# A change to a kernel

A Trainium2 kernel in Tile for eight cores. Each change is traced through the code before it is run; then its result is given, and at the end why.

## The inputs

From the reference program:

~~~python
D_MODEL = 1024
BATCH = 1
SEQ = 512
DEPTH = 2
CHUNK = 64
Q_BLOCK = 128
CONV_K = 4
EPS = 1e-6
GLA_HEADS = 4
GLA_DK = 64
GLA_DV = 128
GLA_QK = GLA_HEADS * GLA_DK
GLA_WIDTH = GLA_HEADS * GLA_DV
GLA_GATE_RANK = 16
GLA_GATE_TEMP = 16.0
DIFF_HEADS = 4
DIFF_DH = 64
DIFF_DV = 2 * DIFF_DH
DIFF_QK = DIFF_HEADS * 2 * DIFF_DH
DIFF_WIDTH = DIFF_HEADS * DIFF_DV
MIX_WIDTH = GLA_WIDTH + DIFF_WIDTH
GLA_CONV_WIDTH = 2 * GLA_QK + GLA_WIDTH
SPLIT_SIZES = (GLA_QK, GLA_QK, GLA_WIDTH, GLA_GATE_RANK, GLA_WIDTH,
               DIFF_QK, DIFF_QK, DIFF_WIDTH, DIFF_WIDTH)
IN_WIDTH = 2 * GLA_QK + 2 * GLA_WIDTH + GLA_GATE_RANK + 2 * DIFF_QK + 2 * DIFF_WIDTH
DEPTH_2 = 1
CHUNK_2 = 128
A_WIDTH = D_MODEL
A_HEADS = 8
A_HEAD_DIM = A_WIDTH // A_HEADS
B_WIDTH = D_MODEL
B_GROUPS = 16
B_GROUP_DIM = B_WIDTH // B_GROUPS
CONV_WIDTH = 3
D_FF = ((8 * D_MODEL // 3 + 127) // 128) * 128
N_IN = 2 * A_WIDTH + 3 * B_WIDTH + 2 * D_MODEL
_drawn_inputs = setup_float32
def setup_float32(seed=0):
    out = dict(first_inputs(seed))
    for name, value in second_inputs(seed + 1).items():
        if name != "x":
            out[name + "_2"] = value
    return out
def setup_float32(seed=0):
    import zlib
    import numpy as np
    out = dict(_drawn_inputs(seed))
    spreads = {}
    factors = {'norm_g': 7.128,
     'w_gk': 3.165,
     'b_gk': 8.0,
     'gla_norm_g': 8.0,
     'qn_g': 8.0,
     'kn_g': 8.0,
     'lam_q1': 5.909,
     'lam_k1': 4.574,
     'lam_q2': 4.798,
     'lam_k2': 6.183,
     'diff_norm_g': 8.0,
     'sgu_norm_2': 200.0,
     'sgu_b_2': 200.0,
     'ffn2_norm_2': 83.912,
     'ffn1_norm_2': 8.0,
     'ffn1_w_in_2': 2.867,
     'ffn1_w_out_2': 2.875,
     'mix_norm_2': 5.925}
    for name, (base, spread) in spreads.items():
        noise = np.random.default_rng([zlib.crc32(name.encode()), seed]).standard_normal(out[name].shape)
        drawn = base * np.exp(spread * noise) if base else spread * noise
        out[name] = __import__('jax').numpy.asarray(drawn.astype(out[name].dtype))
    for name, factor in factors.items():
        out[name] = (out[name] * factor).astype(out[name].dtype)
    return out
def setup_inputs():
    return {k: jnp.asarray(v).astype(jnp.bfloat16) for k, v in setup_float32(0).items()}
~~~

## The kernel

This version passes the check below. Parts that the changes do not touch are left out, as marked.

~~~python
import math
import concourse.bass as bass
from concourse import mybir
from concourse.masks import make_identity
AF = mybir.ActivationFunctionType
ALU = mybir.AluOpType
AX = mybir.AxisListType
F32, BF, F16 = mybir.dt.float32, mybir.dt.bfloat16, mybir.dt.float16
G8 = [list(range(8))]
ALL = ("core_a", "core_b", "hbm")
T = 512
SC1 = 1.0 / 16.0
H = 256
GC = 0.044715
GS = 1.5957691216057308 * GC
SC2 = 1.0 / 256.0
EPS = 1e-6
LAM_INIT = [0.8 - 0.6 * math.exp(-0.3 * l) for l in range(2)]
def input_shard_spec():
    return {
        "norm_g": (None, ALL),
        "w_out": (None, None, ALL),
        "ffn1_norm_2": (None, ALL),
        "mix_norm_2": (None, ALL),
        "ffn2_norm_2": (None, ALL),
        "final_norm_2": (ALL,),
# ... lines 27 to 39 left out
    def __init__(self, slots, w=0.12, wp=0.12):
        self.free = {}
        self.w, self.wp = w, wp
        self.slots = {k: [0.0] * n for k, n in slots.items()}
        self.chains = []
        self.seq = 0
    def add(self, prio, gen, t=0.0):
# ... lines 47 to 99 left out
            self.free[eng] = end + (0.6 if eng == "X" else 0.0)
            for a in rel:
                self.slots[a].append(end + 0.2)
            self.step(c, end + 0.2)
def O(eng, dur, fn, acq=None, rel=None):
    return (eng, dur, fn, acq or "", rel or "")
def kernel(tc, ins, outs):
    nc = tc.nc
# ... lines 108 to 117 stand in the diff
    ):
        uid = [0]
        def sb(shape, dt=F32, tag=None, bufs=1):
            uid[0] += 1
            nm = f"{tag or 't'}_{uid[0]}"
            return pool.tile(shape, dt, name=nm, tag=tag or nm, bufs=bufs)
        def tmpf(tag, shape=(128, H), dt=F32, bufs=2):
            return sb(list(shape), dt, tag=tag, bufs=bufs)
        def psA(shape=(128, 512), dt=F32):
            uid[0] += 1
            return pp.tile(list(shape), dt, name=f"pa{uid[0]}", tag="A", bufs=5)
        def psB(shape=(128, 512), dt=F32):
            uid[0] += 1
            return pp.tile(list(shape), dt, name=f"pb{uid[0]}", tag="B", bufs=3)
        def hsl(h):
            return slice(H * h, H * h + H)
        GA = "R p f -> S p R f"
        GR = "R p f -> S (R p) f"
        A2A = "R p S f -> S p R f"
        def xchg(*items):
            with tc.collective(replica_groups=G8, shared_outs=[o for o, _, _ in items], sems=len(items)) as cc:
                incs = []
                for n, (o, i, kind) in enumerate(items):
                    kw = dict(rearrange=kind) if kind == A2A else dict(repeat=kind)
# ... lines 142 to 149 stand in the diff
                out=rowsA[3 * l : 3 * l + 3, :],
# ... lines 151 to 170 stand in the diff
        make_identity(nc, idb[:])
        id16 = sb([128, 128], F16)
        DVE.tensor_copy(id16[:], idb[:])
        ones_b = sb([128, 128], BF)
        DVE.memset(ones_b[:], 1.0)
        cst = sb([128, 4], F32)
        DVE.memset(cst[:, 0:1], EPS * SC1 * SC1)
# ... lines 178 to 183 stand in the diff
        POOL.memset(blk[:], 0.0)
        POOL.memset(blk[0:64, 0:64], 1.0)
        POOL.memset(blk[64:128, 64:128], 1.0)
        blkf = sb([128, 128], F32)
        POOL.tensor_copy(blkf[:], blk[:])
        scm = sb([128, H], F32)
        POOL.memset(scm[:], 1.0)
        POOL.memset(scm[:].rearrange("p (n c) -> p n c", c=64)[:, :, 0:1], 0.0)
        arow = sb([1, 128], BF)
        POOL.memset(arow[:], 0.0)
        POOL.memset(arow[:, 0:64], 1.0)
        nrow = sb([1, 64], BF)
        POOL.memset(nrow[:], -1e30)
        upad = [sb([128, T + 3], F16) for _ in range(2)]
        for u in upad:
            POOL.memset(u[:, 0:3], 0.0)
# ... lines 200 to 205 stand in the diff
        DVE.tensor_copy(colC0[:], pc0[:, 0:8])
        cc0 = sb([128, 8], F32)
        DVE.tensor_scalar(cc0[:], colC0[:], -44.0, None, op0=ALU.max)
        def sigm(dst, src, scale=-1.0):
            ACT.activation(dst, src, AF.Exp, scale=scale)
            ACT.activation(dst, dst, AF.Ln, bias=1.0)
            ACT.activation(dst, dst, AF.Exp, scale=-1.0)
# ... lines 213 to 217 left out
        DVE.tensor_tensor(cv[:, :, 1], cact[:], cv[:, :, 0], op=ALU.subtract)
        pA = psB([128, 16], BF)
        PE.transpose(pA[:, 0:8], rowsA[:], idb[0:8, 0:8])
# ... lines 221 to 224 left out
        sh16 = sb([128, 2], F16)
        adat = sb([128, 2], F32)
        def ada(l, j):
            pm = psB([128, 2])
            for k in range(8):
                PE.matmul(pm[:], wada[l][:, k, j, :], cv[:, k, :], start=(k == 0), stop=(k == 7))
            DVE.tensor_copy(adat[:], pm[:])
            DVE.scalar_tensor_tensor(
                mod[:, l, j : j + 1],
                adat[:, 0:1],
                adat[:, 1:2],
                colA[:, 3 * l + j : 3 * l + j + 1],
                op0=ALU.add,
                op1=ALU.add,
            )
            if j == 1:
                DVE.tensor_scalar(
                    gs[:, l : l + 1], mod[:, l, 1:2], 1.0, 1.0 if l == 0 else SC1, op0=ALU.add, op1=ALU.mult
                )
                DVE.tensor_tensor(gs[:, l : l + 1], gs[:, l : l + 1], colA[:, 6 + l : 7 + l], op=ALU.mult)
            if j == 0:
                DVE.tensor_copy(sh16[:, l : l + 1], mod[:, l, 0:1])
        ada(0, 1)
        gsall = sb([128, 8, 1], F32)
        shall = [sb([128, 8, 1], F16) for _ in range(2)]
        xchg((gsall[:], gs[:, 0:1], GA))
        win = [sb([128, 8, 512], BF, tag=f"W{i}") for i in range(2)]
        gate(win[0][0:1, 0, 0:1])
        def load_win(l):
            offs = [
                (0, 64, hd * 64 + isd * 1552 + hxd * 64),
                (64, 64, hd * 64 + isd * 1360 + hxd * 64 + 256),
                (128, 128, hd * 128 + isd * 1552 + 512),
                (256, 128, isd * 1552 + hxd * 128 + 1024),
                (384, 128, hd * 128 + isd * 2048 + 1040),
            ]
            for c0, n, off in offs:
                SP.dma_start(
                    out=win[l][:, :, c0 : c0 + n],
# ... lines 264 to 294 stand in the diff
        load_ada(1, 2)
        wo = [sb([128, 8, 128], BF) for _ in range(2)]
        def load_wo(l):
            SP.dma_start(out=wo[l][:], in_=ins["w_out"][l].rearrange("(k p) c -> p k c", p=128))
# ... lines 299 to 337 stand in the diff
        bias_ps = psB([128, 4])
        rB = None
        for t in range(4):
            cs = slice(128 * t, 128 * t + 128)
            p = psA()
            for k in range(8):
                PE.matmul(p[:], whi[:, k, cs], xall[:, k, :], start=(k == 0), stop=(k == 7 and t >= 2))
# ... lines 345 to 350 stand in the diff
                ln0 = sb([128, T], F32, tag="w5")
# ... lines 352 to 358 stand in the diff
                            bias_ps[:, u : u + 1],
                            win[0][:, k, 128 * u : 128 * u + 128],
                            shall[0][:, k, :],
                            start=(k == 0),
                            stop=(k == 7),
# ... lines 364 to 417 stand in the diff
            yield O("ACT", 0.52, lambda: ACT.activation(buf, buf, AF.Exp, scale=-1.0))
        def c_tail(ps_o, zt, zbias, zs, gcol, osc, og, evo, evz, evdone):
            yield evo
            sq = tmpf("sq", dt=BF)
            yield O("ACT", 0.3, lambda: ACT.activation(sq[:], ps_o, AF.Square, scale=osc))
            p = [None]
            def mm():
                p[0] = psB([128, H])
# ... lines 426 to 429 left out
            yield O("DVE", 0.4, lambda: DVE.scalar_tensor_tensor(zsg[:], zt, zbias, zs, op0=ALU.add, op1=ALU.mult))
            ln = tmpf("w1")
            yield O(
                "ACT",
                0.36,
                lambda: ACT.activation(ln[:], p[0][:], AF.Ln, scale=1.0 / 128.0, bias=cst[:, 2:3]),
# ... lines 436 to 438 left out
            yield O("ACT", 0.31, lambda: ACT.activation(ln[:], ln[:], AF.Exp, scale=-0.5))
# ... lines 440 to 444 left out
            t = yield O("DVE", 0.34, lambda: DVE.tensor_tensor(og, ps_o, zsg[:], op=ALU.mult))
            evdone.t = t
        Sst = sb([64, 8, 128], F32, tag="wlo")
        qT = [sb([128, T], F32, tag="dq0"), sb([128, T], F16, tag="dq1")]
        kT = [sb([128, T], F32, tag="dk0"), sb([128, T], F16, tag="dk1")]
        vTs = sb([128, 4, 128], F16, tag="dvT")
        zsA = sb([128, T], F32, tag="zs")
        qvA = sb([128, 2, T], F16, tag="gqv2")
        kvA = sb([128, 4, 192], F16, tag="gkv")
        avA = sb([128, 8], F32, tag="gav")
        prT = [sb([128, 4, 2, T], F16, tag="xtok") for _ in range(1)][0]
# ... lines 456 to 458 left out
        def gla_states(S, h, evkv, evo, po):
            yield evkv
            pu = []
            def um():
                for _ in range(2):
                    pu.append(psB([64, 2, 128]))
# ... lines 465 to 470 left out
            S16 = sb([64, 4, 128], F16, tag="gS16", bufs=2)
            evs = [Ev() for _ in range(4)]
            def rd(n):
                yield evs[n]
                g = 4 * h + n
                yield O("ACT", 0.2, lambda: ACT.activation(S16[:, n, :], Sst[:, g, :], AF.Copy))
# ... lines 477 to 502 left out
        def gla1(l, tmp, bias, og):
            S = Sched({"B": 2, "U": 1})
            evkd, evqv, evdf, evkv = Ev(), Ev(), Ev(), Ev()
            def g_gate():
                gl = sb([16, T], F16, tag="gl")
                yield O("DVE", 0.3, lambda: DVE.tensor_scalar(gl[:], tmp[2][0:16, :], bias[0:16, 2:3], None, op0=ALU.add))
                py = psA()
                yield O("PE", 0.3, lambda: PE.matmul(py[:], nwgk[:, l, :], gl[:], start=True, stop=True))
                y = sb([128, T], F32, tag="w2")
                yield O(
                    "DVE",
                    0.66,
                    lambda: DVE.tensor_scalar(y[:], py[:], nbgk[:, l : l + 1], 40.0, op0=ALU.add, op1=ALU.min),
                )
                yield O("ACT", 0.52, lambda: ACT.activation(y[:], y[:], AF.Exp))
                yield O("ACT", 0.52, lambda: ACT.activation(y[:], y[:], AF.Ln, bias=1.0))
                sp = sb([128, T], F32, tag="w3")
                yield O(
                    "DVE",
                    0.66,
                    lambda: DVE.scalar_tensor_tensor(
                        sp[:], py[:], nbgk[:, l : l + 1], y[:], op0=ALU.add, op1=ALU.max
                    ),
                )
                cs = sb([128, T], F32, tag="w4")
                for h in range(2):
                    yield O(
                        "DVE",
                        0.58,
                        lambda: DVE.tensor_tensor_scan(
                            cs[:, hsl(h)], scm[:], sp[:, hsl(h)], 0.0, op0=ALU.mult, op1=ALU.add
                        ),
                    )
                cs3 = cs[:].rearrange("p (n c) -> p n c", c=64)
                yield O(
                    "DVE",
                    0.6,
                    lambda: DVE.tensor_tensor(
                        df[64:128], cs3[64:128], cs3[64:128, :, 63:64].to_broadcast([64, 8, 64]), op=ALU.subtract
                    ),
                )
                evdf.t = yield O(
                    "ACT", 0.52, lambda: ACT.activation(df[64:128], df[64:128], AF.Exp, scale=1.0 / 16.0)
                )
                yield O(
                    "ACT", 0.1, lambda: ACT.activation(avA[0:64, :], cs3[0:64, :, 63], AF.Exp, scale=-1.0 / 16.0)
                )
            df = sb([128, 8, 64], F32, tag="w5")
            pqv = [psA() for _ in range(2)]
            sg = sb([128, 2, T], F32, tag="gsg")
            evc = [Ev(), Ev()]
            def g_conv(t):
                yield O(
                    "DVE",
                    0.4,
                    lambda: DVE.tensor_scalar(upad[t][:, 3 : 3 + T], tmp[t][:], bias[:, t : t + 1], None, op0=ALU.add),
# ... lines 559 to 565 left out
                yield O("DVE", 0.6, lambda: DVE.tensor_scalar(sg[:, t, :], pqv[t][:], -44.0, None, op0=ALU.max))
                yield from c_sigm(sg[:, t, :])
                evc[t].t = yield O(
                    "DVE", 0.6, lambda: DVE.tensor_tensor(qvA[:, t, :], pqv[t][:], sg[:, t, :], op=ALU.mult)
# ... lines 570 to 590 left out
                evkv.t = yield O("DVE", 0.45, lambda: DVE.tensor_copy(kvA[:], pT[0][:]), None, "B")
# ... lines 592 to 613 left out
        def gla2(l, tmp, bias, og):
            S = Sched({"B": 2, "U": 1})
# ... lines 616 to 629 left out
        def diff_one(i, m, n, evp, l):
# ... lines 631 to 643 left out
            evp.t = yield O(
                "ACT",
                0.25 + n / 1200.0,
                lambda: ACT.activation(
# ... lines 648 to 650 left out
                    bias=nmA[:, i, m : m + 1],
# ... lines 652 to 662 left out
                "DVE", 0.08, lambda: DVE.tensor_tensor(rc[:, 1:2], rc[:, 1:2], nlam[:, l : l + 1], op=ALU.mult)
# ... lines 664 to 698 left out
        def diff1(l, tmp, bias, og):
            S = Sched({"A": 4, "B": 2})
# ... lines 701 to 703 left out
            DVE.tensor_tensor(b2[:], bias[:, 0:1], gqk[:, l : l + 1], op=ALU.mult)
            evq = [Ev(), Ev()]
            evqk = Ev()
            def g_norm(t):
                sq = sb([128, T], sdt, tag=f"w{2+t}")
                yield O("ACT", 0.62, lambda: ACT.activation(sq[:], tmp[t][:], AF.Square, bias=bias[:, t : t + 1]))
                p = [None]
                def mm():
                    p[0] = psB()
# ... lines 713 to 715 left out
                yield O(
                    "ACT",
                    0.57,
                    lambda: ACT.activation(rr[:], p[0][:], AF.Ln, scale=1.0 / 64.0, bias=cst[:, 2:3]),
# ... lines 720 to 722 left out
                yield O("ACT", 0.52, lambda: ACT.activation(rr[:], rr[:], AF.Exp, scale=-0.5))
                if t == 0:
                    evq[0].t = yield O("DVE", 0.6, lambda: DVE.tensor_tensor(q[:], t2[:], rr[:], op=ALU.mult))
                else:
                    evq[1].t = yield O(
                        "DVE",
                        0.66,
                        lambda: DVE.scalar_tensor_tensor(
                            k[:], tmp[1][:], bias[:, 1:2], rr[:], op0=ALU.add, op1=ALU.mult
# ... lines 732 to 736 left out
            def g_q2():
                yield O(
                    "DVE",
                    0.45,
                    lambda: DVE.tensor_scalar(t2[:], tmp[0][:], gqk[:, l : l + 1], b2[:], op0=ALU.mult, op1=ALU.add),
                )
            def g_v():
                v16 = sb([128, T], F16, tag="gkd")
                yield O("DVE", 0.4, lambda: DVE.tensor_scalar(v16[:], tmp[2][:], bias[:, 2:3], None, op0=ALU.add))
                pT = [None]
                def tr():
                    pT[0] = psB([128, 4, 128], F16)
                    for c in range(4):
                        PE.transpose(pT[0][:, c, :], v16[:, 128 * c : 128 * c + 128], id16[:])
                yield O("PE", 0.4, tr, "B")
                yield O("DVE", 0.34, lambda: DVE.tensor_copy(vTs[:], pT[0][:]), None, "B")
            evz = Ev()
            def g_z():
                yield O(
                    "DVE",
                    0.4,
                    lambda: DVE.tensor_scalar(zsA[:], tmp[3][:], bias[:, 3:4], -44.0, op0=ALU.add, op1=ALU.max),
# ... lines 759 to 763 left out
            po = psB([128, H])
# ... lines 765 to 770 left out
            evp = [[Ev(), Ev()] for _ in range(4)]
# ... lines 772 to 777 left out
            S.add(
                1, c_tail(po[:], tmp[3][:, hs_], bias[:, 3:4], zsA[:, hs_], zg[:, l : l + 1], 1.0, og, evo, evz, evd)
            )
            S.run()
        def diff2(l, tmp, bias, og):
            S = Sched({"B": 2})
            z, evo, evd = Ev(), Ev(), Ev()
            z.t = 0.0
            po = psA([128, H])
# ... lines 787 to 790 left out
            S.add(
                3, c_tail(po[:], tmp[3][:, hs_], bias[:, 3:4], zsA[:, hs_], zg[:, l : l + 1], 1.0, og, evo, z, evd)
            )
            S.run()
        def arm(l, h, tmp, bias):
            og = sb([128, H], F16, tag="og", bufs=2)
            with tc.If(pid < 4) as cmp:
                (gla1, gla2)[h](l, tmp, bias, og[:])
            with cmp.Else():
                (diff1, diff2)[h](l, tmp, bias, og[:])
            return og
        def new_hs(dt=F16):
            return sb([128, 8, H], dt, tag="hs", bufs=5)
        fw1 = [sb([128, 8, 704], BF, tag=("Wf", "W1")[i]) for i in range(2)]
        fw2 = [sb([128, 3, 1024], BF, tag=("Va", "xall")[i]) for i in range(2)]
        wm = sb([128, 8, 7, 128], BF)
        wpr_t = sb([128, 3, 8, 128], BF, tag="whi")
        wpr = [wpr_t[:, i] for i in range(3)]
        def ffn_pieces(i):
            w = ins[f"ffn{i+1}_w_in_2"][0]
            w2 = ins[f"ffn{i+1}_w_out_2"][0]
            def p1(kh, gu):
                d = fw1[i][:, 4 * kh : 4 * kh + 4, 352 * gu : 352 * gu + 352]
                return d, lambda: SP.dma_start(
                    out=d,
                    in_=w[512 * kh : 512 * kh + 512, bass.ds(pid * 352 + 2816 * gu, 352)].rearrange(
                        "(k p) c -> p k c", p=128
                    ),
                )
            def p2(k):
                if k < 2:
                    return fw2[i][:, k, :], lambda: SP.dma_start(out=fw2[i][:, k, :], in_=w2[128 * k : 128 * k + 128, :])
                return fw2[i][0:96, 2, :], lambda: SP.dma_start(out=fw2[i][0:96, 2, :], in_=w2[256:352, :])
            return [p1(kh, gu) for kh in range(2) for gu in range(2)] + [p2(k) for k in range(3)]
        def load_wm(j):
            SP.dma_start(
# ... lines 827 to 832 stand in the diff
        ada(1, 2)
        pX = psB([128, 512], BF)
        for c in range(4):
            PE.transpose(pX[:, 128 * c : 128 * c + 128], xo[:, c, :], idb[:])
# ... lines 837 to 850 stand in the diff
        S = Sched({"A": 5, "B": 3, "X": 1})
        def c_send(h, x32, gcol, D, prio):
            xs = tmpf("xs", dt=F16)
            D["evx"], D["evs"] = Ev(), Ev()
            yield O("DVE", 0.26, lambda: DVE.tensor_scalar(xs[:], x32[:], gcol, None, op0=ALU.mult))
            sq = tmpf("sqx", dt=BF)
            r = sb([1, H], F32, tag="ssr", bufs=2)
            def ssq():
                p = [None]
                def mm():
                    p[0] = psB([1, H])
                    PE.matmul(p[0][:], ones_b[:, 0:1], sq[:], start=True, stop=True)
                yield O("PE", 0.15, mm, "B")
                yield O("DVE", 0.33, lambda: DVE.tensor_copy(r[:], p[0][:]), None, "B")
            yield O("ACT", 0.31, lambda: ACT.activation(sq[:], x32[:], AF.Square))
            yield from ssq()
            def ex():
                D["hs"] = new_hs()
                D["ss"] = sb([8, H], F32, tag="ssall", bufs=2)
                xchg((D["hs"][:], xs[:], GA), (D["ss"][:], r[:], GR))
            t = yield O("X", 2.6, ex)
            D["evx"].t = t
        def c_norm(D, sc, epscol):
# ... lines 874 to 876 left out
            def mm():
                p[0] = psB([128, H])
                PE.matmul(p[0][:], ones_f[0:8, :], D["ss"][:], start=True, stop=True)
# ... lines 880 to 882 left out
            yield O(
                "ACT",
                0.36,
                lambda: ACT.activation(
                    r[:], p[0][:], AF.Ln, scale=sc * sc / 1024.0, bias=cst[:, epscol : epscol + 1]
# ... lines 888 to 891 left out
            D["evr"].t = yield O("ACT", 0.31, lambda: ACT.activation(r[:], r[:], AF.Exp, scale=-0.5))
        def c_wout(l, h, oa, xold, gcol, X, D, sc, epscol, prio):
            p = [None]
            def mm():
                p[0] = psA([128, H])
# ... lines 897 to 912 left out
        for h, oa in ((0, oA), (1, oB)):
            S.add(h, c_wout(0, h, oa, xT0[:, hsl(h)], gs[:, 1:2], X, D1[h], SC1, 0, h), 3.0 * h)
        bias1 = sb([128, 4], F32, tag="bias", bufs=2)
        def c_bias():
            bp = [None]
            def mm():
                bp[0] = psB([128, 4])
                for u in range(4):
                    for k in range(8):
                        PE.matmul(
                            bp[0][:, u : u + 1],
                            win[1][:, k, 128 * u : 128 * u + 128],
                            shall[1][:, k, :],
# ... lines 926 to 929 left out
            yield O("DVE", 0.07, lambda: DVE.tensor_copy(bias1[:], bp[0][:]), None, "B")
        S.add(2, c_bias())
        tmp1 = [sb([128, T], F32, tag="mz", bufs=4) for _ in range(4)]
        def c_proj1(h):
            yield (D1[h], "evx")
            yield D1[h]["evx"]
            for t2 in range(2):
                p = [None]
                def mm():
                    p[0] = psA([128, 2, H])
                    for u in range(2):
                        t = 2 * t2 + u
                        for k in range(8):
                            PE.matmul(
                                p[0][:, u, :],
                                win[1][:, k, 128 * t : 128 * t + 128],
# ... lines 946 to 958 left out
                                tmp1[2 * t2 + u][:, hsl(h)], p[0][:, u, :], D1[h]["rb"][:], op=ALU.mult
                            ),
                            None,
                            "A" if u == 1 else None,
                        )
                S.add(3, ev(p, t2))
        S.add(2, c_proj1(0))
# ... lines 966 to 971 stand in the diff
            SP.dma_start(out=wpr[i], in_=ins[nm][0].rearrange("(k p) c -> p k c", p=128))
        ws_q = sb([128, 128], BF)
        SP.dma_start(out=ws_q[:], in_=ins["sgu_w_2"][0, 0])
        brow = sb([1, 128], BF)
        SP.dma_start(out=brow[:], in_=ins["sgu_b_2"][0])
        gsgu = sb([1, 128], BF)
        SP.dma_start(out=gsgu[:], in_=ins["sgu_norm_2"][0:1, bass.ds(pid * 128, 128)])
        cw2 = sb([3, 128], BF)
        SP.dma_start(out=cw2[:], in_=ins["conv_w_2"][0])
        ogA = arm(1, 0, tmp1, bias1)
        oA = new_hs()
        xchg((oA[:], ogA[:], GA))
        pW = psB([128, 128], BF)
        PE.transpose(pW[:], ws_q[:], idb[:])
        wsT = sb([128, 128], BF)
        DVE.tensor_copy(wsT[:], pW[:])
        pG = psB([128, 128])
# ... lines 989 to 991 left out
        pC2 = psB([128, 4], BF)
        PE.transpose(pC2[:, 0:3], cw2[:], idb[0:3, 0:3])
# ... lines 994 to 996 left out
        for j in range(3):
            DVE.tensor_scalar(diag2[:, j, :], idb[:], colC[:, j : j + 1], None, op0=ALU.mult)
# ... lines 999 to 1001 left out
        ogB = arm(1, 1, tmp1, bias1)
        oB = new_hs()
        xchg((oB[:], ogB[:], GA))
        S = Sched({"A": 5, "B": 3, "Z": 4, "W": 2}, 0.15, 0.75)
        sizes = [128, 128, 96]
        XN = [[None, None] for _ in range(4)]
        DN = [[dict(), dict()] for _ in range(4)]
        def wait_key(d, key):
            yield (d, key)
        def c_ffn(i, h, Xo, Xn, Din, after):
# ... lines 1012 to 1016 left out
            evh = [Ev() for _ in range(3)]
            def tailt(t, p):
# ... lines 1019 to 1022 left out
                gu1 = sb([128, 2, H], F32, tag="mz", bufs=4)
                yield O(
                    "DVE",
                    0.6,
                    lambda: DVE.tensor_tensor(
                        gu1[0:m], p[0][0:m], rb[0:m, :].unsqueeze(1).to_broadcast([m, 2, H]), op=ALU.mult
# ... lines 1029 to 1033 left out
                yield O("DVE", 0.2, lambda: DVE.tensor_scalar(c[0:m, :], gu1[0:m, 0, :], -44.0, None, op0=ALU.max))
# ... lines 1035 to 1043 left out
                for sc, bias_, fn in ((-1.0, None, AF.Exp), (1.0, 1.0, AF.Ln), (-1.0, None, AF.Exp)):
                    yield O(
                        "ACT",
                        0.31,
                        lambda: ACT.activation(c[0:m, :], c[0:m, :], fn, scale=sc, **({"bias": 1.0} if bias_ else {})),
# ... lines 1049 to 1051 left out
                    "DVE", 0.34, lambda: DVE.tensor_tensor(hid[0:m, t, :], w[0:m, :], c[0:m, :], op=ALU.mult), None, "ZW"
                )
            for t in range(3):
                m = sizes[t]
                p = [None]
                def mm():
                    p[0] = psA([128, 2, H])
                    for gu in range(2):
                        c0 = 352 * gu + 128 * t
                        for k in range(8):
                            PE.matmul(
                                p[0][0:m, gu, :],
                                fw1[i][:, k, c0 : c0 + m],
# ... lines 1065 to 1073 left out
            evp = [Ev() for _ in range(4)]
            def evac(s2, p):
                dst = part[:, 2 * s2 : 2 * s2 + 2, :]
                if s2 % 2:
                    evp[s2].t = yield O("ACT", 0.48, lambda: ACT.activation(dst, p[0][:], AF.Copy), None, "A")
                else:
                    evp[s2].t = yield O("DVE", 0.6, lambda: DVE.tensor_copy(dst, p[0][:]), None, "A")
            for s2 in range(4):
                p = [None]
                def mm():
                    p[0] = psA([128, 2, H])
# ... lines 1085 to 1100 left out
            yield O("X", 2.4, lambda: xchg((red[:], part[:], A2A)))
            p = [None]
            def idm():
                p[0] = psA([128, H])
                for s in range(8):
                    PE.matmul(p[0][:], idb[:], red[:, s, :], start=(s == 0), stop=(s == 7))
# ... lines 1107 to 1118 left out
            def f(h, xn):
                yield from c_send(h, xn, gcol, Dn[h], h)
                yield from c_norm(Dn[h], SC2, 1)
# ... lines 1122 to 1124 left out
            hids.append(sb([128, 2, 3, H], BF, tag="Vb"))
            ios.append((sb([128, 2, 8, H], BF, tag="xtok"), sb([128, 2, 8, H], BF, tag="hsq")))
# ... lines 1127 to 1151 left out
                    "DVE", 0.6, lambda: DVE.tensor_tensor(z[:], p[0][:], bc2(Din["rb"]), op=ALU.mult), "Z", "A"
# ... lines 1153 to 1160 left out
                yield O("DVE", 0.34, lambda: DVE.tensor_scalar(q[:], q[:], -44.0 / GS, None, op0=ALU.max))
# ... lines 1162 to 1165 left out
                yield O("DVE", 0.6, lambda: DVE.tensor_tensor(vu[:], z[:], q[:], op=ALU.mult), None, "Z")
# ... lines 1167 to 1173 left out
                yield O("DVE", 0.2, lambda: DVE.tensor_copy(vT[:], pv[0][:]), None, "B")
# ... lines 1175 to 1209 left out
                    "DVE", 0.34, lambda: DVE.tensor_tensor(ya[:], pm[0][:], vu[:, 1, :], op=ALU.mult), None, "B"
# ... lines 1211 to 1218 left out
                yield O("DVE", 0.34, lambda: DVE.tensor_tensor(c[:], p[0][:, 0, :], rb[:], op=ALU.mult), "W")
                yield O("DVE", 0.34, lambda: DVE.tensor_tensor(t[:], p[0][:, 1, :], rb[:], op=ALU.mult), None, "A")
# ... lines 1221 to 1233 left out
                    "DVE", 0.34, lambda: DVE.tensor_tensor(b[:], p[0][:, 0, :], Din["rb"][:], op=ALU.mult), None, "A"
# ... lines 1235 to 1241 left out
                    "DVE", 0.6, lambda: DVE.tensor_tensor(g[:], p[0][:], bc2(Din["rb"]), op=ALU.mult), None, "A"
                )
                yield O("DVE", 0.34, lambda: DVE.tensor_scalar(g[:], g[:], -44.0, None, op0=ALU.max))
# ... lines 1245 to 1269 left out
                "DVE", 0.34, lambda: DVE.tensor_tensor(yb[:], p[0][:], m_["b"][:], op=ALU.mult), None, "B"
# ... lines 1271 to 1289 left out
            yield O("DVE", 0.6, lambda: DVE.tensor_tensor(mm_[:], p[0][:], m_["g"][:], op=ALU.mult), "Z", "A")
            mg = tmpf("mgx", dt=BF)
            yield O("DVE", 0.34, lambda: DVE.tensor_tensor(mg[:], mm_[:, 0, :], mm_[:, 1, :], op=ALU.add), None, "Z")
# ... lines 1293 to 1303 left out
            yield O("DVE", 0.34, lambda: DVE.tensor_tensor(xn[:], p[0][:], XN[1][h][:], op=ALU.add), None, "A")
# ... lines 1305 to 1322 left out
            yield O("DVE", 0.2, lambda: DVE.tensor_scalar(gx[:], xf[:], colB[:, 37:38], None, op0=ALU.mult))
# ... lines 1324 to 1338 left out
            yield O("DVE", 0.2, lambda: DVE.tensor_copy(pay[:], p["f"][:]), None, "B")
            fp = sb([128, 2], F32, tag="ssv", bufs=2)
            yield O("DVE", 0.07, lambda: DVE.tensor_copy(fp[:], p["s"][:]), None, "B")
# ... lines 1342 to 1354 left out
            oo = sb([128, 2, 8, 128], BF, tag=("wlo", "gsg")[h])
            def st(c):
                def f():
                    r0 = 256 * h + 128 * c
                    src = p["fin"][:, :, 128 * c : 128 * c + 128]
                    if c == 0:
                        DVE.tensor_scalar(oo[:, c], src, s[:, c : c + 1], None, op0=ALU.mult)
                    else:
                        ACT.activation(oo[:, c], src, AF.Copy, scale=s[:, c : c + 1])
                    SP.dma_start(out=out[0, r0 : r0 + 128, :], in_=oo[:, c].rearrange("p r f -> p (r f)"))
# ... lines 1365 to 1370 left out
~~~

## The check

Each version is built for the chip and then run in the instruction-level simulator with its race detector on. The run must end, and the outputs must be finite and agree with the reference within bounds. A version can fail by a data race, a semaphore race, a deadlock, NaN or inf, wrong values, a read of memory that it has not written, or a refusal by the build. The simulator fills memory that was never written with NaN and refuses most reads of bytes that still belong to an earlier tile. Tile gives a tile its slot at its first write; tiles of one tag take their slots in the order in which the code first writes them, while other ready work may be reordered; a deadlock over slots is found when the kernel is built.

## Change 1, to the kernel above

~~~diff
--- before.py
+++ after.py
@@ -108,10 +108,6 @@
     out = outs[0]
     PE, ACT, DVE, POOL, SP = nc.tensor, nc.scalar, nc.vector, nc.gpsimd, nc.sync
     ET = mybir.EngineType
-    pid = nc.partition_id()
-    hd = pid % 4
-    isd = pid // 4
-    hxd = hd * isd
     SET_LE = "natural_log_exp_and_others"
     with tc.sbuf_pool(name="sb", bufs=1) as pool, tc.psum_pool(name="ps", bufs=1) as pp, tc.manual_schedule(
         engines={ET.Activation, ET.SP, ET.PE, ET.DVE, ET.Pool}
@@ -142,8 +138,28 @@
                     incs.append(cc.remote_dma_broadcast_einops(o, i, remote_sem=cc.sems[n], **kw))
                 for n, (o, _, _) in enumerate(items):
                     cc.wait_inc(cc.sems[n], incs[n], acquire=[o])
+        x_tok = sb([128, 4, 1024], BF, tag="xtok")
+        def load_x(c):
+            SP.dma_start(
+                out=x_tok[:, 2 * c : 2 * c + 2, :],
+                in_=ins["x"][0, 256 * c : 256 * c + 256, :].rearrange("(c p) d -> p c d", p=128),
+            )
         rowsC = sb([8, 128], BF)
         SP.dma_start(out=rowsC[:], in_=ins["c"][0].rearrange("(k p) -> k p", p=128))
+        load_x(0)
+        pid = nc.partition_id()
+        hd = pid % 4
+        isd = pid // 4
+        hxd = hd * isd
+        wada = [sb([128, 8, 3, 128], BF, tag=("Va", "Vb")[i]) for i in range(2)]
+        def load_ada(l, j):
+            SP.dma_start(
+                out=wada[l][:, :, j, :],
+                in_=ins["w_ada"][l, :, bass.ds(pid * 128 + 1024 * j, 128)].rearrange("(k p) c -> p k c", p=128),
+            )
+        load_ada(0, 1)
+        load_x(1)
+        load_ada(0, 0)
         rowsA = sb([8, 128], BF)
         for l in range(2):
             ACT.dma_start(
@@ -151,20 +167,6 @@
                 in_=ins["b_ada"][l].rearrange("(j c) -> j c", j=3)[:, bass.ds(pid * 128, 128)],
             )
         ACT.dma_start(out=rowsA[6:8, :], in_=ins["norm_g"][:, :])
-        wada = [sb([128, 8, 3, 128], BF, tag=("Va", "Vb")[i]) for i in range(2)]
-        def load_ada(l, j):
-            SP.dma_start(
-                out=wada[l][:, :, j, :],
-                in_=ins["w_ada"][l, :, bass.ds(pid * 128 + 1024 * j, 128)].rearrange("(k p) c -> p k c", p=128),
-            )
-        load_ada(0, 1)
-        x_tok = sb([128, 4, 1024], BF, tag="xtok")
-        for c in range(2):
-            SP.dma_start(
-                out=x_tok[:, 2 * c : 2 * c + 2, :],
-                in_=ins["x"][0, 256 * c : 256 * c + 256, :].rearrange("(c p) d -> p c d", p=128),
-            )
-        load_ada(0, 0)
         def gate(t):
             DVE.memset(t, 0.0)
         idb = sb([128, 128], BF)
@@ -178,6 +180,8 @@
         DVE.memset(cst[:, 1:2], EPS * SC2 * SC2)
         DVE.memset(cst[:, 2:3], EPS)
         ACT.preload_act_table_set(SET_LE)
+        warm = sb([128, 8, 1], F32)
+        xchg((warm[:], cst[:, 0:1], GA))
         ones_f = sb([64, 128], F32)
         POOL.memset(ones_f[:], 1.0)
         blk = sb([128, 128], BF)
@@ -200,6 +204,32 @@
         NB = 40
         rowsB = sb([NB, 128], BF)
         POOL.memset(rowsB[:], 0.0)
+        for half in range(2):
+            cs = slice(64 * half, 64 * half + 64)
+            SP.dma_start(out=rowsB[20:22, cs], in_=ins["qn_g"][:, :])
+            SP.dma_start(out=rowsB[22:24, cs], in_=ins["kn_g"][:, :])
+        SP.dma_start(out=rowsB[16:18, :], in_=ins["gla_norm_g"][:, :])
+        SP.dma_start(out=rowsB[18:20, :], in_=ins["diff_norm_g"][:, :])
+        for i, nm in enumerate(["lam_q1", "lam_k1", "lam_q2", "lam_k2"]):
+            SP.dma_start(out=rowsB[26 + 2 * i : 28 + 2 * i, 0:64], in_=ins[nm][:, :])
+        cw = ins["conv_w"]
+        wgk = sb([16, 2, 128], BF)
+        def load_wgk():
+            for l in range(2):
+                SP.dma_start(
+                    out=rowsB[8 * l : 8 * l + 4, :].rearrange("j (h c) -> j h c", h=2),
+                    in_=cw[l, :, 0:512].rearrange("j (h c) -> j h c", h=2)[:, :, bass.ds(hd * 64, 64)],
+                )
+                SP.dma_start(out=rowsB[8 * l + 4 : 8 * l + 8, :], in_=cw[l, :, bass.ds(hd * 128 + 512, 128)])
+            for half in range(2):
+                cs = slice(64 * half, 64 * half + 64)
+                SP.dma_start(out=rowsB[24:26, cs], in_=ins["b_gk"][:, bass.ds(hd * 64, 64)])
+                SP.dma_start(
+                    out=wgk[:, :, cs], in_=ins["w_gk"][:, :, bass.ds(hd * 64, 64)].rearrange("l r c -> r l c")
+                )
+            for i, nm in enumerate(["ffn1_norm_2", "mix_norm_2", "ffn2_norm_2"]):
+                SP.dma_start(out=rowsB[34 + i : 35 + i, :], in_=ins[nm][:, :])
+            SP.dma_start(out=rowsB[37:38, :], in_=ins["final_norm_2"][:].unsqueeze(0))
         pc0 = psB([128, 16], BF)
         PE.transpose(pc0[:, 0:8], rowsC[:], idb[0:8, 0:8])
         colC0 = sb([128, 8], F32)
@@ -264,31 +294,7 @@
                     in_=ins["w_in"][l, :, bass.ds(off, n)].rearrange("(k p) c -> p k c", p=128),
                 )
         load_win(0)
-        xo = sb([128, 4, 128], BF)
-        SP.dma_start(out=xo[:], in_=ins["x"][0, :, bass.ds(pid * 128, 128)].rearrange("(c p) d -> p c d", p=128))
-        cw = ins["conv_w"]
-        for l in range(2):
-            SP.dma_start(out=rowsB[8 * l : 8 * l + 4, 0:64], in_=cw[l, :, bass.ds(hd * 64, 64)])
-            SP.dma_start(out=rowsB[8 * l : 8 * l + 4, 64:128], in_=cw[l, :, bass.ds(hd * 64 + 256, 64)])
-            SP.dma_start(out=rowsB[8 * l + 4 : 8 * l + 8, :], in_=cw[l, :, bass.ds(hd * 128 + 512, 128)])
-        SP.dma_start(out=rowsB[16:18, :], in_=ins["gla_norm_g"][:, :])
-        SP.dma_start(out=rowsB[18:20, :], in_=ins["diff_norm_g"][:, :])
-        for half in range(2):
-            cs = slice(64 * half, 64 * half + 64)
-            SP.dma_start(out=rowsB[20:22, cs], in_=ins["qn_g"][:, :])
-            SP.dma_start(out=rowsB[22:24, cs], in_=ins["kn_g"][:, :])
-            SP.dma_start(out=rowsB[24:26, cs], in_=ins["b_gk"][:, bass.ds(hd * 64, 64)])
-        for i, nm in enumerate(["lam_q1", "lam_k1", "lam_q2", "lam_k2"]):
-            SP.dma_start(out=rowsB[26 + 2 * i : 28 + 2 * i, 0:64], in_=ins[nm][:, :])
-        for i, nm in enumerate(["ffn1_norm_2", "mix_norm_2", "ffn2_norm_2"]):
-            SP.dma_start(out=rowsB[34 + i : 35 + i, :], in_=ins[nm][:, :])
-        SP.dma_start(out=rowsB[37:38, :], in_=ins["final_norm_2"][:].unsqueeze(0))
-        wgk = sb([16, 2, 128], BF)
-        for l in range(2):
-            for half in range(2):
-                SP.dma_start(
-                    out=wgk[:, l, 64 * half : 64 * half + 64], in_=ins["w_gk"][l, :, bass.ds(hd * 64, 64)]
-                )
+        load_wgk()
         load_ada(0, 2)
         load_ada(1, 1)
         load_ada(1, 0)
@@ -299,39 +305,99 @@
         load_wo(0)
         load_win(1)
         load_wo(1)
+        xo = sb([128, 4, 128], BF)
+        SP.dma_start(out=xo[:], in_=ins["x"][0, :, bass.ds(pid * 128, 128)].rearrange("(c p) d -> p c d", p=128))
         xall = sb([128, 8, T], BF, tag="xall")
-        for k in range(8):
-            pX = psA([128, 512], BF)
-            for c in range(4):
-                PE.transpose(
-                    pX[:, 128 * c : 128 * c + 128], x_tok[:, c, 128 * k : 128 * k + 128], idb[:]
-                )
-            if k % 2:
-                ACT.activation(xall[:, k, :], pX[:], AF.Copy)
-            else:
-                DVE.tensor_copy(xall[:, k, :], pX[:])
         sqx = sb([128, 8, T], BF, tag="hsq")
-        for k in range(8):
-            if k % 2:
-                ACT.activation(sqx[:, k, :], xall[:, k, :], AF.Square)
-            else:
-                POOL.tensor_tensor(sqx[:, k, :], xall[:, k, :], xall[:, k, :], op=ALU.mult)
-        ada(0, 0)
-        xchg((shall[0][:], sh16[:, 0:1], GA))
+        for g in range(2):
+            for k2 in range(4):
+                pX = psA([128, 2, H], BF)
+                for u in range(2):
+                    k = 2 * k2 + u
+                    for c in range(2):
+                        PE.transpose(
+                            pX[:, u, 128 * c : 128 * c + 128], x_tok[:, 2 * g + c, 128 * k : 128 * k + 128], idb[:]
+                        )
+                dst = xall[:, 2 * k2 : 2 * k2 + 2, H * g : H * g + H]
+                if k2 % 2:
+                    ACT.activation(dst, pX[:], AF.Copy)
+                else:
+                    DVE.tensor_copy(dst, pX[:])
+                sdst = sqx[:, 2 * k2 : 2 * k2 + 2, H * g : H * g + H]
+                if k2 % 2:
+                    ACT.activation(sdst, dst, AF.Square)
+                else:
+                    POOL.tensor_tensor(sdst, dst, dst, op=ALU.mult)
+        colB = sb([128, NB], F32)
+        diag = sb([128, 2, 8, 128], F16)
+        lamp = sb([64, 4], F32)
+        nwgk = sb([16, 2, 128], BF)
+        nbgk = sb([128, 2], F32)
+        gqk = sb([128, 2], F32)
+        zg = sb([128, 2], F32)
+        gcol8 = sb([128, 2], F32)
+        lexp = sb([128, 4], F32)
+        nlam = sb([128, 2], F32)
+        g2 = sb([128, 4], F32)
+        def params():
+            pC = psB([128, NB], BF)
+            PE.transpose(pC[:], rowsB[:], idb[0:NB, 0:NB])
+            DVE.tensor_copy(colB[:], pC[:])
+            for l in range(2):
+                for j in range(8):
+                    if l == 0:
+                        DVE.tensor_scalar(diag[:, l, j, :], id16[:], colB[:, j : j + 1], None, op0=ALU.mult)
+                    else:
+                        ACT.activation(diag[:, l, j, :], id16[:], AF.Copy, scale=colB[:, 8 + j : 9 + j])
+            for l in range(2):
+                for q in range(2):
+                    a = 26 + 4 * q + l
+                    DVE.tensor_tensor(
+                        lamp[:, 2 * l + q : 2 * l + q + 1], colB[0:64, a : a + 1], colB[0:64, a + 2 : a + 3], op=ALU.mult
+                    )
+            DVE.tensor_scalar(nwgk[:], wgk[:], -1.0, None, op0=ALU.mult)
+            DVE.tensor_scalar(nbgk[:], colB[:, 24:26], -1.0, None, op0=ALU.mult)
+            DVE.tensor_scalar(gcol8[:], colB[:, 16:18], 0.125, None, op0=ALU.mult)
+            for l in range(2):
+                DVE.tensor_scalar(zg[:, l : l + 1], colB[:, 18 + l : 19 + l], 1.0 - LAM_INIT[l], None, op0=ALU.mult)
+                DVE.scalar_tensor_tensor(
+                    gqk[:, l : l + 1],
+                    colB[:, 20 + l : 21 + l],
+                    0.125,
+                    colB[:, 22 + l : 23 + l],
+                    op0=ALU.mult,
+                    op1=ALU.mult,
+                )
+            pL = psB([128, 4])
+            PE.matmul(pL[:], ones_f[0:64, :], lamp[:], start=True, stop=True)
+            ACT.activation(lexp[:], pL[:], AF.Exp)
+            for l in range(2):
+                DVE.tensor_tensor(
+                    nlam[:, l : l + 1], lexp[:, 2 * l + 1 : 2 * l + 2], lexp[:, 2 * l : 2 * l + 1], op=ALU.subtract
+                )
+                DVE.tensor_scalar(nlam[:, l : l + 1], nlam[:, l : l + 1], -LAM_INIT[l], None, op0=ALU.add)
+            DVE.tensor_scalar(g2[:], colB[:, 34:38], SC2, None, op0=ALU.mult)
         whi = sb([128, 8, 512], F16, tag="whi")
         wlo = sb([128, 8, 256], F16, tag="wlo")
-        for t in range(4):
+        def scale_hi(t):
             cs = slice(128 * t, 128 * t + 128)
             for k in range(8):
                 if t == 2:
                     ACT.activation(whi[:, k, cs], win[0][:, k, cs], AF.Copy, scale=gsall[:, k, :])
                 else:
-                    DVE.tensor_scalar(whi[:, k, cs], win[0][:, k, cs], gsall[:, k, :], None, op0=ALU.mult)
+                    (POOL if t == 3 else DVE).tensor_scalar(
+                        whi[:, k, cs], win[0][:, k, cs], gsall[:, k, :], 1.0, op0=ALU.mult, op1=ALU.mult
+                    )
+        def scale_lo(t):
+            cs = slice(128 * t, 128 * t + 128)
+            for k in range(8):
+                DVE.scalar_tensor_tensor(
+                    wlo[:, k, cs], win[0][:, k, cs], gsall[:, k, :], whi[:, k, cs], op0=ALU.mult, op1=ALU.subtract
+                )
+        for t in range(4):
+            scale_hi(t)
             if t < 2:
-                for k in range(8):
-                    DVE.scalar_tensor_tensor(
-                        wlo[:, k, cs], win[0][:, k, cs], gsall[:, k, :], whi[:, k, cs], op0=ALU.mult, op1=ALU.subtract
-                    )
+                scale_lo(t)
         pss0 = psB()
         tmp = [sb([128, T], F32, tag="mz", bufs=4) for _ in range(4)]
         bias = sb([128, 4], F32, tag="bias", bufs=2)
@@ -345,6 +411,10 @@
             if t < 2:
                 for k in range(8):
                     PE.matmul(p[:], wlo[:, k, cs], xall[:, k, :], start=False, stop=(k == 7))
+            if t == 1:
+                ada(0, 0)
+                xchg((shall[0][:], sh16[:, 0:1], GA))
+                params()
             if t == 0:
                 for k in range(8):
                     PE.matmul(pss0[:], ones_b[:], sqx[:, k, :], start=(k == 0), stop=(k == 7))
@@ -352,7 +422,7 @@
                 ACT.activation(ln0[:], pss0[:], AF.Ln, scale=1.0 / 1024.0, bias=cst[:, 2:3])
                 rB = sb([128, T], F32, tag="rB0")
                 ACT.activation(rB[:], ln0[:], AF.Exp, scale=-0.5)
-            if t == 2:
+            if t == 3:
                 for u in range(4):
                     for k in range(8):
                         PE.matmul(
@@ -364,54 +434,6 @@
                         )
                 DVE.tensor_copy(bias[:], bias_ps[:])
             DVE.tensor_tensor(tmp[t][:], p[:], rB[:], op=ALU.mult)
-        pC = psB([128, NB], BF)
-        PE.transpose(pC[:], rowsB[:], idb[0:NB, 0:NB])
-        colB = sb([128, NB], F32)
-        DVE.tensor_copy(colB[:], pC[:])
-        diag = sb([128, 2, 8, 128], F16)
-        for l in range(2):
-            for j in range(8):
-                if l == 0:
-                    DVE.tensor_scalar(diag[:, l, j, :], id16[:], colB[:, j : j + 1], None, op0=ALU.mult)
-                else:
-                    ACT.activation(diag[:, l, j, :], id16[:], AF.Copy, scale=colB[:, 8 + j : 9 + j])
-        lamp = sb([64, 4], F32)
-        for l in range(2):
-            for q in range(2):
-                a = 26 + 4 * q + l
-                DVE.tensor_tensor(
-                    lamp[:, 2 * l + q : 2 * l + q + 1], colB[0:64, a : a + 1], colB[0:64, a + 2 : a + 3], op=ALU.mult
-                )
-        nwgk = sb([16, 2, 128], BF)
-        DVE.tensor_scalar(nwgk[:], wgk[:], -1.0, None, op0=ALU.mult)
-        nbgk = sb([128, 2], F32)
-        DVE.tensor_scalar(nbgk[:], colB[:, 24:26], -1.0, None, op0=ALU.mult)
-        gqk = sb([128, 2], F32)
-        zg = sb([128, 2], F32)
-        gcol8 = sb([128, 2], F32)
-        DVE.tensor_scalar(gcol8[:], colB[:, 16:18], 0.125, None, op0=ALU.mult)
-        for l in range(2):
-            DVE.tensor_scalar(zg[:, l : l + 1], colB[:, 18 + l : 19 + l], 1.0 - LAM_INIT[l], None, op0=ALU.mult)
-            DVE.scalar_tensor_tensor(
-                gqk[:, l : l + 1],
-                colB[:, 20 + l : 21 + l],
-                0.125,
-                colB[:, 22 + l : 23 + l],
-                op0=ALU.mult,
-                op1=ALU.mult,
-            )
-        pL = psB([128, 4])
-        PE.matmul(pL[:], ones_f[0:64, :], lamp[:], start=True, stop=True)
-        lexp = sb([128, 4], F32)
-        ACT.activation(lexp[:], pL[:], AF.Exp)
-        nlam = sb([128, 2], F32)
-        for l in range(2):
-            DVE.tensor_tensor(
-                nlam[:, l : l + 1], lexp[:, 2 * l + 1 : 2 * l + 2], lexp[:, 2 * l : 2 * l + 1], op=ALU.subtract
-            )
-            DVE.tensor_scalar(nlam[:, l : l + 1], nlam[:, l : l + 1], -LAM_INIT[l], None, op0=ALU.add)
-        g2 = sb([128, 4], F32)
-        DVE.tensor_scalar(g2[:], colB[:, 34:38], SC2, None, op0=ALU.mult)
         def c_sigm(buf, prio=0):
             yield O("ACT", 0.52, lambda: ACT.activation(buf, buf, AF.Exp, scale=-1.0))
             yield O("ACT", 0.52, lambda: ACT.activation(buf, buf, AF.Ln, bias=1.0))
@@ -827,6 +849,14 @@
                 out=wm[:, :, j, :],
                 in_=ins["w_in_2"][0, :, bass.ds(pid * 128 + 1024 * j, 128)].rearrange("(k p) c -> p k c", p=128),
             )
+        gate(fw1[0][0:1, 0, 0:1])
+        for _, f in ffn_pieces(0)[:4]:
+            f()
+        for j in (1, 0, 3):
+            load_wm(j)
+        ogA = arm(0, 0, tmp, bias)
+        oA = new_hs()
+        xchg((oA[:], ogA[:], GA))
         ada(0, 2)
         ada(1, 1)
         ada(1, 0)
@@ -837,14 +867,6 @@
         xT0 = sb([128, T], F32, tag="xT0")
         DVE.tensor_copy(xT0[:], pX[:])
         xchg((shall[1][:], sh16[:, 1:2], GA))
-        gate(fw1[0][0:1, 0, 0:1])
-        for _, f in ffn_pieces(0):
-            f()
-        for j in (1, 0, 3):
-            load_wm(j)
-        ogA = arm(0, 0, tmp, bias)
-        oA = new_hs()
-        xchg((oA[:], ogA[:], GA))
         ogB = arm(0, 1, tmp, bias)
         oB = new_hs()
         xchg((oB[:], ogB[:], GA))
@@ -966,6 +988,8 @@
         S.add(2, c_proj1(1))
         S.run()
         gate(wm[0:1, 0, 2, 0:1])
+        for _, f in ffn_pieces(0)[4:]:
+            f()
         for j in (2, 4, 5, 6):
             load_wm(j)
         for i, nm in enumerate(["w_proj_a_2", "w_proj_b_2", "w_out_2"]):
~~~

### Trace

1. Hunks in order.
 - `pid`, `hd`, `isd`, `hxd` move down past `load_x(0)`.
 - x loads split into `load_x(0)` and `load_x(1)`; `wada` (tags Va, Vb) and `load_ada` move up.
 - New tile `warm` [128,8,1] F32 and a new `xchg`.
 - `rowsB` loads split: static rows 16-23 and 26-33 early, the rest in `load_wgk`, reshaped.
 - `xo` load moves later.
 - xall and sqx built in token halves through `psA((128,2,H),BF)`.
 - Parameter work becomes `params()`, called at t == 1 with `ada(0, 0)` and the `shall[0]` exchange.
 - `scale_hi` sends t == 3 to Pool; the bias group moves from t == 2 to t == 3.
 - `arm(0,0)` and its exchange move ahead of `ada(0,2)`, `ada(1,1)`, `ada(1,0)`; `ffn_pieces(0)` splits into `[:4]` and `[4:]`.

2. Is `pid` used before its new definition? The statements before it are `SET_LE`, the helper definitions, the rowsC load and `load_x(0)`; `load_x` uses only `c`. The first readers are `load_ada(0, 1)` and the ACT loads of rowsA, both below it. `hd` is first read inside `load_wgk` and `load_win`, called later still. Closed by the placement of `pid = nc.partition_id()`.

3. Warm exchange. Kind GA takes "R p f -> S p R f": input `cst[:, 0:1]` is [128,1] F32, output [128,8,1] F32, the same shapes as `gsall[:]` with `gs[:, 0:1]`. The source is written by `DVE.memset(cst[:, 0:1], ...)`, and columns 1 and 2 are set before the exchange too. Could a peer's write land on other data? `warm` has its own tag, so no earlier or later tile shares its slot, and it is named in `shared_outs`. Nobody reads it; `cc.wait_inc(..., acquire=[o])` still consumes the increment. The exchange stands outside any `If`, so all eight cores meet it in one order. `warm` grows a partition by 32 bytes; no total can be formed from the printed lines.

4. rowsB. `POOL.memset(rowsB[:], 0.0)` precedes every load in code order, so each load is a tracked write after it. Rows: 0-15 conv, 16-17 gla, 18-19 diff, 20-23 qn/kn, 24-25 b_gk, 26-33 lambdas, 34-36 norms, 37 final. All old rows are present once. The conv load for l = 1: output `rowsB[8:12]` as [4,2,64]; input `cw[1,:,0:512]` as [4,2,256], sliced at hd*64, giving columns hd*64 and 256+hd*64. These are the two old slices. For wgk, output `wgk[:, :, cs]` is [16,2,64], input l r c → r l c is [16,2,64]; equal. `load_wgk()` is called before `params()` reads `rowsB` and `wgk`.

5. xall halves. Trip g=0,k2=0: u=0,c=0 transposes `x_tok[:,0,0:128]` into `pX[:,0,0:128]`; c=1 uses chunk 1 into 128:256. Middle g=0,k2=3,u=1: k=7. Last g=1,k2=3,u=1,c=1: chunk 3, features 896:1024, to `pX[:,1,128:256]`, copied to `xall[:,6:8,256:512]`, so token 384+ lands at column 384+. Right. The tile is 1024 bytes per partition, inside one 2 KiB bank. The Trainium skill's PSUM page says a 2-byte transpose writes pairs as aligned words; runs of 128 starting at even offsets satisfy that. Reads of bf16 from PSUM by ACT and DVE are legal. Pool squares `dst`, which is SBUF, never `pX`, so the ban on GpSimd in PSUM is respected. Eight pX tiles rotate through five A slots, each freed by its single copy, which waits on nothing later on its engine.

6. `scale_hi(3)` on Pool: `win[0]`, `gsall[:, k, :]`, `whi` are all SBUF; the scalar is [128,1] F32. Multiplying again by 1.0 leaves the value. The Trainium skill does not say that GpSimd refuses `tensor_scalar` with a pointer scalar; DVE in the passing code takes a pointer and an immediate together. Some risk remains on legality, with no line against it. Columns 384:512 are read by PE at t == 3, after that write in code order.

7. t loop, PSUM and queues. t=0: p, then wlo, pss0, ACT makes rB, DVE makes tmp[0]. t=1: p finished with `stop=(k == 7)` of wlo before `ada(0, 0)` touches another B tile. B tiles in order: pss0, pm, pC, pL, bias_ps; each is drained by an ACT or DVE read standing just after its writes. Is there a cycle in params? PE transposes pC; DVE copies colB, makes diag l=0, lamp; PE runs pL; ACT makes its eight diags from colB, then lexp; DVE nlam waits on lexp. ACT's needs are colB and pL only; PE's pL needs lamp, which DVE issues before nlam. No back edge. DVE then does tmp[1], releasing that A tile; at most p1 and p2 are live meanwhile, under five.

8. Bias at t == 3 reads `shall[0][:, k, :]`, filled by the exchange at t == 1. `bias_ps` columns u are sequential groups, each complete before the next start clears the bank's bits, so no partial sum is overwritten. `DVE.tensor_copy(bias[:], ...)` precedes the arm.

9. Did an unprinted-order name get lost in `params()`? Its outputs colB, diag, lamp, nwgk, nbgk, gqk, zg, gcol8, lexp, nlam, g2 are all made outside and only written inside, so later closures see them. Assigned locals (pC, pL, a, q) are not needed outside. `ones_f` has 64 rows, matching lamp [64,4].

10. Arm moved ahead of the ada calls. Does the arm need their results? It takes tmp, bias and the parameters; mod, `gs[:,1:2]` and sh16 column 1 are read later, in `c_wout` and the `shall[1]` exchange before `c_bias`. Do arm tiles take slots the ada calls still read? wada holds Va and Vb; printed arm tags are wlo, xtok, w1 to w5, dq*, gsg, gkv and the like. wlo's last read is t == 1, x_tok's the transposes; both are earlier. Some arm lines are left out. `pX` for xT0 is one B tile between arms, drained by the xT0 copy.

11. Split of `ffn_pieces(0)`. The danger: `fw2[0]` shares tag Va with `wada[0]`, which `ada(0, 2)` reads after the arm now. If the p2 pieces had stayed ahead, the slot would be wanted before its last read. `[:4]` is the four `p1` entries, writing only `fw1[0]`, tag Wf; indices 4 to 6 are `p2`. `ffn_pieces(0)[4:]` stands after `S.run()`, well past `ada(0, 2)`, and before the ffn scheduler reads fw2[0]. `fw1[0]` first write is its gate, as needed. `load_wm` writes wm, untagged by others.

12. `xo` is loaded after `load_wo(1)` and read at the transposes after the arm; loads in front of it wait on nothing later. Closed.

13. Weighing: no certain fault emerged. The riskiest access is the Va takeover by `fw2[0]`, closed by `ffn_pieces(0)[4:]` after `S.run()`; next is Pool's `tensor_scalar`, which could only draw a build refusal. The forecast is that the version passes.

Verdict before the run: it passes the check (chance of passing: 87 in 100).

### Result

The version passed the check.

## Why change 1 passed

A near version deadlocked:

~~~text
concourse.bass_interp.DeadlockException: Deadlock detected!
Tile Va_95_548 (needed by I-560, InstDMACopy from kernel.py::844) is waiting for a slot of tag 'Va' of pool 'sb' (bufs=1); all of that tag's slots are held by Va_3_113.
If the tiles on a line above must be live at the same time, raise bufs= for their tag or give some of them another tag.
Core 0, ins I-561, InstDMACopy from kernel.py::844 deadlocked waiting for instruction I-560, InstDMACopy from kernel.py::844 to start in instruction I-561
Core 0, ins I-562, InstDMACopy from kernel.py::845 deadlocked waiting for instruction I-561, InstDMACopy from kernel.py::844 to start in instruction I-562
[cut]
~~~

From that version to this one:

~~~diff
--- before.py
+++ after.py
@@ -855,6 +855,4 @@
         for j in (1, 0, 3):
             load_wm(j)
-        for _, f in ffn_pieces(0)[4:]:
-            f()
         ogA = arm(0, 0, tmp, bias)
         oA = new_hs()
@@ -991,4 +989,6 @@
         S.run()
         gate(wm[0:1, 0, 2, 0:1])
+        for _, f in ffn_pieces(0)[4:]:
+            f()
         for j in (2, 4, 5, 6):
             load_wm(j)
~~~

`fw2[0]` is created with tag "Va", the one slot that `wada[0]` holds. In this version `ada(0, 2)`, the last printed reader of `wada[0]`, moves behind `arm(0, 0, tmp, bias)`. Any write of `fw2[0]` that SP meets before that arm would wait for a release that comes only after it. The change therefore sends `ffn_pieces(0)[:4]` early: the four `p1` pieces, which write only `fw1[0]`. `for _, f in ffn_pieces(0)[4:]:`, the three `p2` pieces, stands after `S.run()`, when `ada(0, 2)` is long issued.

The near version put the `[4:]` loop in front of the arm. Its message matches: `Va_95_548`, needed by I-560, waits while `Va_3_113` holds the slot; I-561 and I-562 queue behind I-560 on SP, and these are the three `p2` copies. By tag, `Va_95_548` is `fw2[0]` and `Va_3_113` is `wada[0]`.

The message is cut, so the way back to I-560 is not shown. Likely SP, stuck there, never gets through the arm's `tc.If`, whose contents Tile schedules as one unit, so `ada(0, 2)` behind it cannot run.

The kernel before the change kept all pieces safe by placing `ada(0, 2)` ahead of them. The rule, a tag with `bufs=1` has one slot that the last read or write of its tile must free, comes from the code and the message.

The trace in hindsight. The forecast was right. Step 11 decided it: it named the `fw2[0]`/`wada[0]` clash on Va and the split that avoids it, which the near run confirms.

Step 3 is false: `cc.wait_inc` "still consumes the increment". It declares the count, and nobody reads `warm`.

Step 7 is false: "at most p1 and p2 are live". PE can also fill the t == 3 tile before the bias group, so while DVE is still in `params()` three A tiles may be live; three is still under five.

The pass settles step 6's doubt about the build accepting Pool's `tensor_scalar`; the chip's behaviour is not run. Step 10 on arm tags rested partly on left-out lines.

To carry over. When a block that last reads a tile is moved later past an `If`, find every tile sharing its tag with `bufs=1` and check that the newcomer's first write still stands after that last read in code order.
